# A change to a kernel

A Trainium2 kernel in raw Bass. Each change is traced through the code before it is run; then its result is given, and at the end why.

## The inputs

From the reference program:

~~~python
D_MODEL = 1024
BATCH = 1
SEQ = 256
DEPTH = 1
HEAD_DIM = 64
DSA_GROUPS = ((128, 1), (512, 4), (2048, 16))
DSA_HEADS_PER_GROUP = 4
DSA_HEADS = DSA_HEADS_PER_GROUP * len(DSA_GROUPS)
MOBA_HEADS = 8
MOBA_BLOCK = 256
MOBA_TOPK = 3
MOBA_Q_CHUNK = 64
D_FF = ((8 * D_MODEL // 3 + 127) // 128) * 128
DSA_WIDTH = DSA_HEADS * HEAD_DIM
MOBA_WIDTH = MOBA_HEADS * HEAD_DIM
DSA_OUT = DSA_HEADS_PER_GROUP * HEAD_DIM
IN_WIDTH = 3 * DSA_WIDTH + 3 * MOBA_WIDTH + 2 * D_MODEL
EPS = 1e-6
NEG = -1e30
f32 = jnp.float32
DEPTH_2 = 2
N_Q_A = 16
N_KV_A = 2
GROUP_A = N_Q_A // N_KV_A
WINDOW = 128
BLOCK = 128
N_H_B = 16
ROT_DIM = HEAD_DIM // 4
ROPE_THETA = 500000.0
D_FF_2 = -(-8 * D_MODEL // (3 * 256)) * 256
N_MIXERS = 2
N_A = (DEPTH_2 + 1) // 2
N_B = DEPTH_2 // 2
QKV_A = (N_Q_A + 2 * N_KV_A) * HEAD_DIM
QKV_B = 3 * N_H_B * HEAD_DIM
_drawn_inputs = setup_inputs
def setup_inputs(seed=0):
    out = dict(first_inputs(seed))
    for name, value in second_inputs(seed + 1).items():
        if name != "x":
            out[name + "_2"] = value
    return out
def setup_inputs(seed=0):
    import zlib
    import numpy as np
    out = dict(_drawn_inputs(seed))
    spreads = {}
    factors = {'norm_ffn1': 5.695,
     'norm_mix': 6.612,
     'norm_ffn2': 7.26,
     'norm_final': 2.768,
     'ada_b_2': 3.764,
     'norm1_g_2': 4.204,
     'q_norm_a_2': 8.0,
     'k_norm_a_2': 8.0,
     'sinks_a_2': 32.297,
     'norm2_g_2': 6.08}
    for name, (base, spread) in spreads.items():
        noise = np.random.default_rng([zlib.crc32(name.encode()), seed]).standard_normal(out[name].shape)
        drawn = base * np.exp(spread * noise) if base else spread * noise
        out[name] = __import__('jax').numpy.asarray(drawn.astype(out[name].dtype))
    for name, factor in factors.items():
        out[name] = (out[name] * factor).astype(out[name].dtype)
    return out
~~~

## The kernel

This version passes the check below. Parts that the changes do not touch are left out, as marked.

~~~python
from contextlib import ExitStack
import numpy as np
import concourse.bass as bass
from concourse import mybir
F32 = mybir.dt.float32
F32R = mybir.dt.float32r
I32 = mybir.dt.int32
ALU = mybir.AluOpType
ACT = mybir.ActivationFunctionType
AX = mybir.AxisListType
P = 128
T = 256
D = 1024
C = D // P
# ... lines 15 to 18 left out
RING = 3
# ... lines 20 to 23 left out
ADA_N = 6 * D // ADA
ADA_UNITS = ADA_N * C
# ... lines 26 to 29 left out
STAGES = [("ffn0", FFN_UNITS), ("w_in", 23), ("w_up", 3), ("w_out", 4), ("ffn1", FFN_UNITS),
          ("qkv_a", 5), ("wo_a", 4), ("ffn2", FFN_UNITS), ("qkv_b", 12), ("wo_b", 4), ("ffn3", FFN_UNITS)]
BASE, TOTAL = {}, 0
for _name, _n in STAGES:
    BASE[_name] = TOTAL
# ... lines 35 to 50 left out
def constants():
# ... lines 52 to 69 left out
    for i, ok in enumerate(groups):
# ... lines 71 to 77 left out
def head_rows(h):
    return slice((h % 2) * HD, (h % 2) * HD + HD)
def attention_jobs_1():
    jobs = []
    sa, sb = slopes(12), slopes(8)
    for i in range(4):
        segs = [(h // 2, 6 + h // 2, 12 + h // 2, head_rows(h), head_rows(h), head_rows(h), 1 + g, -8.0 * sa[h])
                for g, h in enumerate((i, 4 + i, 8 + i))]
# ... lines 86 to 97 left out
GQA_STEPS = [(), (), (0,), (1, 2), (3, 4), (5, 6, 7, 8, 9, 10)]
# ... lines 99 to 102 left out
def attention_jobs_2():
    jobs = []
    for m in range(8):
        segs = []
        for h in (2 * m, 2 * m + 1):
            kv = h // 8
            segs.append((m, K_DUP + kv, 9, head_rows(h), slice(kv * HD, kv * HD + HD), head_rows(h), 0, 1.0))
        jobs.append((False, segs, m))
    return jobs
def program(nc, inp, out):
    with ExitStack() as ctx:
        def sb(name, shape, dt=F32):
            return ctx.enter_context(nc.sbuf_tensor(name, shape, dt))
        def sem(name):
            return ctx.enter_context(nc.semaphore(name))
# ... lines 118 to 120 left out
        xT = sb("xT", [P, C, T])
        h_hi_t = sb("h_hi_t", [P, C, T], F32R)
        h_lo_t = sb("h_lo_t", [P, C, T], F32R)
        ada_raw = sb("ada_raw", [P, 3, ADA])
        ada_acc = sb("ada_acc", [P, 6 * D])
# ... lines 126 to 128 left out
        mod = sb("mod", [P, 2, 48])
        mod_g = sb("mod_g", [P, 2, 2, C])
        cond = sb("cond", [P, C])
# ... lines 132 to 143 left out
        z_buf = overlay("z_buf", 46 * T, [P, 4, 2, SEG])
        sp_buf = overlay("sp_buf", 46 * T + 8 * SEG, [P, 2, 2, SEG])
        hid = overlay("hid", 0, [P, 2, 512])
        hid_hi = overlay("hid_hi", 1024, [P, 2, 512], F32R)
        hid_lo = overlay("hid_lo", 2048, [P, 2, 512], F32R)
        silu_g = overlay("silu_g", 3072, [P, 2, 512])
        tmp = overlay("tmp", 46 * T, [P, C, T])
        rstd = overlay("rstd", 46 * T + UNIT, [P, T])
        std = overlay("std", 46 * T + UNIT + T, [P, T])
        x_in = overlay("x_in", 0, [P, 2, D])
        vec_in = overlay("vec_in", 2 * D, [P, 2, P])
        out_sb = overlay("out_sb", 0, [P, 2, D])
        qk_sq = overlay("qk_sq", 24 * T, [P, 10, T])
        rope = overlay("rope", 36 * T, [P, 6, T])
        rot_g = overlay("rot_g", 34 * T, [P, 2, P])
        pos_i = overlay("pos_i", 42 * T, [P, T], I32)
        ps = ctx.enter_context(nc.psum_tensor("ps", [P, 8, 512], F32))
        ident, ones = const[:, C_IDENT:C_IDENT + P], const[:, C_ONES:C_ONES + P]
        block_ones, rot = const[:, C_BLOCK:C_BLOCK + P], const[:, C_ROT:C_ROT + P]
        tri = const[:, C_TRI:C_TRI + P]
        eps = const[:, C_EPS:C_EPS + 1]
        def qk_tiles(g):
            return slice(8, 9) if g == 0 else slice(2 * g - 2, 2 * g)
        def dist(i):
            return const[:, C_DIST + i * SEG:C_DIST + (i + 1) * SEG]
        w_loaded = [sem(f"w_loaded{i}") for i in range(RING)]
        ada_loaded = [sem(f"ada_loaded{i}") for i in range(3)]
        hi_ready, lo_ready, unit_done = sem("hi_ready"), sem("lo_ready"), sem("unit_done")
        ada_used = sem("ada_used")
        const_in, dist_in, mask2_in = sem("const_in"), sem("dist_in"), sem("mask2_in")
        x_loaded, vec_loaded = sem("x_loaded"), sem("vec_loaded")
        cond_in, sinks_in, pos_in = sem("cond_in"), sem("sinks_in"), sem("pos_in")
        vec_ps, vec_ready, cond_ready = sem("vec_ps"), sem("vec_ready"), sem("cond_ready")
        x_ps, x_new = sem("x_ps"), sem("x_new")
        sq_ready, ss_done, std_ready = sem("sq_ready"), sem("ss_done"), sem("std_ready")
        rstd_ready, t_ready = sem("rstd_ready"), sem("t_ready")
        h_hi, h_lo = sem("h_hi"), sem("h_lo")
        silu_done, hid_done, hidhi_done, hidlo_done = (sem("silu_done"), sem("hid_done"), sem("hidhi_done"),
                                                       sem("hidlo_done"))
        acc_done = sem("acc_done")
        proj_out = sem("proj_out")
        vt_done, v_ready = sem("vt_done"), sem("v_ready")
        mod_ps, mod_sum, mod_done, modg_done = sem("mod_ps"), sem("mod_sum"), sem("mod_done"), sem("modg_done")
        up_done = sem("up_done")
        gates_ready, merge_a, merge_b, merge_m = sem("gates_ready"), sem("merge_a"), sem("merge_b"), sem("merge_m")
        qk_ss, qk_std, qk_rstd, rot_ready = sem("qk_ss"), sem("qk_std"), sem("qk_rstd"), sem("rot_ready")
        qk_rot, qk_sin, qk_cos, k_sum = sem("qk_rot"), sem("qk_sin"), sem("qk_cos"), sem("k_sum")
        qk_done, k_dup = sem("qk_done"), sem("k_dup")
        rope_v, rope_s, rope_a = sem("rope_v"), sem("rope_s"), sem("rope_a")
        out_ps, out_ready, stored = sem("out_ps"), sem("out_ready"), sem("stored")
        A = [{n: sem(f"at{k}_{n}") for n in ("scores", "moved", "max", "nmax", "exp", "sink", "sum", "rcp",
                                             "probs", "turned", "copied", "pv", "out")} for k in (1, 2)]
        S = {n: sem(f"st_{n}") for n in ("z", "zm", "abs", "e", "ln", "sp", "c", "ex", "a", "pv", "out")}
        block = ctx.enter_context(nc.Block())
        def wait(eng, s, n):
            if not isinstance(n, int) or n > 0:
                eng.wait_ge(s, n)
        def ffn_gate(f, p):
            u0 = BASE[f"ffn{f}"]
            return u0 if isinstance(p, int) and p == 0 else p * 3 + (u0 - 1)
        def ffn_down(f, p):
            u0 = BASE[f"ffn{f}"]
            return u0 + FFN_UNITS - 1 if isinstance(p, int) and p == PAIRS - 1 else p * 3 + (u0 + 4)
        def ffn_slots(f, first):
            u0 = BASE[f"ffn{f}"]
            return [(u0 + k) % RING for k in ((0, 1, 2) if first else (2, 3, 4))]
        LOOPED = (PAIRS - 3) // 2
# ... lines 211 to 217 stand in the diff
                else:
                    sp.wait_ge(lo_ready, u - (RING - 1))
                n = src.shape[1]
                sp.dma_start(raw[:, slot, :].rearrange("p (c n) -> p c n", c=n), src).then_inc(w_loaded[slot], 16)
            def columns(name, first):
                w = inp[name].rearrange("(c p) n -> p c n", p=P)
                return w[:, :, bass.ds(first, T)]
            def rows(name, first):
                w = inp[name].rearrange("(c p) n -> p c n", p=P)
                return w[:, bass.ds(first, 2), :]
            def ffn(f):
                names = ("ffn1_gate", "ffn1_up", "ffn1_down"), ("ffn2_gate", "ffn2_up", "ffn2_down"), \
                    ("w_gate_0", "w_up_0", "w_down_0"), ("w_gate_1", "w_up_1", "w_down_1")
                gate, up, down = names[f]
                def pair(p, first=False):
                    g, u, d = ffn_slots(f, first)
                    load(ffn_gate(f, p), g, columns(gate, p * T))
                    load(ffn_gate(f, p) + 1, u, columns(up, p * T))
                    if not first:
                        load(ffn_down(f, p - 1), d, rows(down, (p - 1) * 2))
                pair(0, True)
                pair(1)
                with sp.Fori(0, LOOPED) as i:
                    pair(i * 2 + 2)
                    pair(i * 2 + 3)
                pair(PAIRS - 1)
# ... lines 244 to 250 left out
            with sp.Fori(0, 3) as i:
# ... lines 252 to 255 left out
            for j, (name, k) in enumerate((("w_up_a", 0), ("w_up_b", 0), ("w_up_b", 2))):
                load(BASE["w_up"] + j, (BASE["w_up"] + j) % RING, rows(name, k))
            run("w_out", "w_out", 0, 4)
            sp.wait_ge(merge_m, 4)
            sp.dma_start(pos_i[:, :], inp["positions"].partition_broadcast(P)).then_inc(pos_in, 16)
            ffn(1)
            sp.wait_ge(A[0]["moved"], 8)
            sp.dma_start(const[:, C_DIST:C_DIST + 2 * SEG], inp["masks"]).then_inc(mask2_in, 16)
            for n in range(5):
                u = BASE["qkv_a"] + n
                load(u, u % RING, columns("wqkv_a", D if n == 0 else (n - 1) * T))
            run("wo_a", "wo_a", 0, 4)
            ffn(2)
            for n in range(12):
                u = BASE["qkv_b"] + n
                load(u, u % RING, columns("wqkv_b", D * (n % 3) + T * (n // 3)))
            run("wo_b", "wo_b", 0, 4)
            ffn(3)
            for t in range(2):
                sp.wait_ge(out_ready, 2 * (t + 1))
                sp.dma_start(out[t * P:(t + 1) * P, :], out_sb[:, t, :]).then_inc(stored, 16)
            sp.wait_ge(stored, 32)
        @block.gpsimd
        def _(pool):
            for layer in range(2):
                w = inp[f"ada_w_{layer}"].rearrange("(p k) n -> p (k n)", p=P)
# ... lines 282 to 292 left out
        def _(act):
            act.dma_start(const[:, 0:C_DIST], inp["const"][:, 0:C_DIST]).then_inc(const_in, 16)
            act.dma_start(vec_in[0:66, 0, :], inp["gains"]).then_inc(vec_loaded, 16)
            act.dma_start(vec_in[0:96, 1, :], inp["ada_b"].rearrange("(a b) -> a b", b=P)).then_inc(vec_loaded, 16)
            act.dma_start(cond[:, :], inp["c"].rearrange("(p k) -> p k", k=C)).then_inc(cond_in, 16)
            act.dma_start(const[:, C_DIST:], inp["const"][:, C_DIST:]).then_inc(dist_in, 16)
            act.dma_start(sinks[:, :], inp["sinks"].partition_broadcast(P)).then_inc(sinks_in, 16)
# ... lines 300 to 346 left out
            def norm(n, shift=None, in_place=False, squared=0, then=None):
                for i in range(squared, 4):
                    squares(n, i)
                if squared < 4:
                    sqrt_table()
                act.wait_ge(ss_done, n + 1)
                act.activation(std[:, :], ps[:, 0, 0:T], ACT.Sqrt, bias=eps, scale=1.0 / D).then_inc(std_ready, 1)
                if in_place:
                    return
                base, t0 = H_BASE[f"norm{n}"], 8 * (n - (n > 3))
                for c in range(C):
                    act.wait_ge(t_ready, t0 + c + 1)
                    if shift is None:
                        act.activation(h_hi_t[:, c, :], tmp[:, c, :], ACT.Copy).then_inc(h_hi, 1)
                    else:
                        act.activation(h_hi_t[:, c, :], tmp[:, c, :], ACT.Identity, bias=shift[:, c:c + 1]) \
                            .then_inc(h_hi, 1)
                if then is not None:
                    hi(then + RING, then % RING)
# ... lines 366 to 375 left out
            def attention(k, jobs):
# ... lines 377 to 412 left out
                def step(t):
                    if 0 <= t - 2 < len(jobs):
                        copy_probs(t - 2)
                    if t < len(jobs):
                        exps(t)
                    if t >= 3:
                        copy_y(t - 3)
                return step
            def stick():
# ... lines 422 to 438 left out
                def step(t):
                    if t < 8:
                        log_sum(t)
                    if 0 <= t - 3 < 8:
                        copy_y(t - 3)
                for n in range(12):
                    u = BASE["qkv_b"] + n
# ... lines 446 to 454 left out
                    if t is not None:
                        step(t)
                for t in range(len(STICK_AFTER), 11):
                    if t - 2 < 8:
                        weights(t - 2)
                    step(t)
# ... lines 461 to 467 left out
            def qk_root(g):
                act.wait_ge(qk_ss, g + 1)
                if g == 0:
                    act.activation(qk_sq[:, 9, :], ps[:, SUM_BANKS[g], 0:T], ACT.Sqrt, bias=eps, scale=1.0 / HD) \
                        .then_inc(qk_std, 1)
                else:
                    act.activation(q_rstd[:, :, 4 * g - 4:4 * g], ps[:, SUM_BANKS[g], 0:8].rearrange(
                        "p (t h) -> p t h", t=2), ACT.Sqrt, bias=eps, scale=1.0 / HD).then_inc(qk_std, 1)
            def duplicate_k():
                act.wait_ge(qk_done, 1)
                for kv in range(2):
                    for half in range(2):
                        i = act.activation(qkv[half * HD:half * HD + HD, K_DUP + kv, :],
# ... lines 481 to 495 left out
            norm(0, squared=4, then=-1)
# ... lines 497 to 499 left out
            norm(1, then=BASE["w_in"] - 1)
# ... lines 501 to 509 left out
            step = attention(0, attention_jobs_1())
            for n in range(9, 23):
# ... lines 512 to 515 left out
                copy_out("w_in", n, W_IN_BANKS[n], ACT.Sigmoid if n >= 18 else ACT.Copy)
                if DSA_FIRST <= n < DSA_FIRST + 11:
                    step(n - DSA_FIRST)
                if n == 18:
                    act.wait_ge(proj_out, 18)
                    act.activation(qkv[:, 30:36, :], qkv[:, 30:36, :], ACT.Sigmoid).then_inc(gates_ready, 1)
            for j in range(2):
                hi(BASE["w_up"] + j + RING, (BASE["w_up"] + j) % RING)
            for c in range(C):
                act.wait_ge(merge_m, c // 2 + 1)
                act.activation(h_hi_t[:, c, :], qkv[:, 30 + c, :], ACT.Copy).then_inc(h_hi, 1)
            hi(BASE["w_up"] + 2 + RING, (BASE["w_up"] + 2) % RING)
            project("w_out", 2)
            norm(2, squared=4, then=BASE["ffn1"] - 1)
            ffn(1)
            norm(3, in_place=True)
            norm(4, shift=mod[:, 0, 0:8], then=BASE["qkv_a"] - 1)
            step = attention(1, attention_jobs_2())
            for n in range(6):
                if n < 5:
                    u = BASE["qkv_a"] + n
                    act.wait_ge(unit_done, u + 1)
                    two = ps[:, n % 2, :].rearrange("p (c n) -> p c n", c=2)
                    t = qk_tiles(n)
                    act.activation(qk_sq[:, t, :], two[:, 0:t.stop - t.start, :], ACT.Square)
                    act.activation(qkv[:, t.start:t.start + 2, :], two, ACT.Copy).then_inc(proj_out, 1)
                    if n < 2:
# ... lines 543 to 558 stand in the diff
            project("wo_a", 5)
            norm(5, shift=mod[:, 0, 24:32], squared=4, then=BASE["ffn2"] - 1)
            ffn(2)
            norm(6, shift=mod[:, 1, 0:8], then=BASE["qkv_b"] - 1)
            stick()
            project("wo_b", 7)
            norm(7, shift=mod[:, 1, 24:32], squared=4, then=BASE["ffn3"] - 1)
            ffn(3)
        @block.vector
        def _(dve):
            V = nc.vector
            def lo(u, slot):
                if isinstance(u, int):
                    if u >= TOTAL:
                        return
                dve.wait_ge(hi_ready, u + 1)
                V.tensor_tensor(w_lo[:, slot, :], raw[:, slot, :], w_hi[:, slot, :].bitcast(F32), ALU.subtract) \
                    .then_inc(lo_ready, 1)
            def ada(n, slot, j, k, layer_start=False, loop=None):
                if loop is None:
                    dve.wait_ge(ada_loaded[slot], 16 * (n // 3 + 1))
                else:
                    i, first = loop
                    dve.wait_ge(ada_loaded[slot], i * 32 + 16 * (first // 3 + 1))
                acc = ada_acc[:, j * ADA:(j + 1) * ADA]
                col = cond[:, k:k + 1] if isinstance(k, int) else cond[:, bass.ds(k, 1)]
                if layer_start:
# ... lines 586 to 589 left out
            def ffn(f):
                def pair(p, par, ada_first=None, loop=None):
# ... lines 592 to 594 left out
                    def ahead(k, slot):
                        lo(ug + (k + RING), slot if loop is not None else (ug + k) % RING)
# ... lines 597 to 637 left out
                for b in range(4):
# ... lines 639 to 646 left out
                    else:
                        for c in (2 * b, 2 * b + 1):
                            gated_add(c, 4 + b, mod[:, f - 2, 40 + c:41 + c])
# ... lines 650 to 652 left out
            def norm(n, gain, shift=None, in_place=False, then=None):
                dve.wait_ge(std_ready, n + 1)
                V.reciprocal(rstd[:, :], std[:, :]).then_inc(rstd_ready, 1)
                dve.wait_ge(rstd_ready, n + 1)
                dve.wait_ge(x_new, X_AFTER[X_BEFORE_NORM[n]])
                def scaled(c):
                    i = V.scalar_tensor_tensor((xT if in_place else tmp)[:, c, :], xT[:, c, :], gain[:, c:c + 1],
                                               rstd[:, :], ALU.mult, ALU.mult)
                    i.then_inc(x_new if in_place else t_ready, 1)
                if in_place:
                    for c in range(C):
                        scaled(c)
                    return
                scaled(0)
                scaled(1)
                for c in range(C):
                    if c + 2 < C:
                        scaled(c + 2)
                    dve.wait_ge(h_hi, H_BASE[f"norm{n}"] + c + 1)
                    V.scalar_tensor_tensor(h_lo_t[:, c, :], tmp[:, c, :], 0.0 if shift is None else shift[:, c:c + 1],
                                           h_hi_t[:, c, :].bitcast(F32), ALU.add, ALU.subtract).then_inc(h_lo, 1)
                if then is not None:
                    lo(then + RING, then % RING)
# ... lines 676 to 681 left out
            def mod_part(layer, j):
                bank = 0 if (layer, j) == (1, 0) else 4
                part = slice(MOD_TILES * j, MOD_TILES * (j + 1))
                dve.wait_ge(mod_ps, 3 * layer + j + 1)
                V.tensor_reduce(mod[:, layer, part], ps[:, bank:bank + 4, :].rearrange("p b (t n) -> p (b t) n", t=4),
# ... lines 687 to 689 left out
                V.tensor_tensor(mod[:, layer, part], mod[:, layer, part], bias, ALU.add).then_inc(mod_done, 1)
            def gains(layer, which, gain):
                dve.wait_ge(mod_done, 3 * layer + 2 * which + 1)
                scale = mod[:, layer, 8 + 24 * which:16 + 24 * which]
                V.scalar_tensor_tensor(mod_g[:, layer, which, :], scale, 1.0, gain, ALU.add, ALU.mult) \
                    .then_inc(modg_done, 1)
            def turned_values(count, tile, bank):
                dve.wait_ge(vt_done, count + 1)
                V.tensor_copy(qkv[:, tile:tile + 2, :], ps[:, bank, :].rearrange("p (c n) -> p c n", c=2)) \
                    .then_inc(v_ready, 1)
            def attention(k, jobs):
                a = A[k]
                def front(j):
# ... lines 703 to 708 left out
                    for s in range(n):
                        if k == 1:
                            for tt, cols in enumerate((slice(0, P), slice(P, SEG))):
# ... lines 712 to 744 left out
                def back(j):
# ... lines 746 to 748 left out
                    step = 2 if joint else 1
# ... lines 750 to 753 left out
                    V.reciprocal(stat[:, b, 0:4:step], stat[:, b, 8:12:step]).then_inc(a["rcp"], 1)
# ... lines 755 to 766 left out
            def merge():
# ... lines 768 to 781 left out
                for j in range(2):
                    lo(BASE["w_up"] + j + RING, (BASE["w_up"] + j) % RING)
# ... lines 784 to 796 left out
                lo(BASE["w_up"] + 2 + RING, (BASE["w_up"] + 2) % RING)
            def angles():
# ... lines 799 to 804 left out
                for i, scale in enumerate((vec_t[:, 64:65], vec_t[:, 65:66])):
# ... lines 806 to 824 left out
                half = 3.1415925
                chain(V.tensor_scalar(rope[:, 3, :], rope[:, 2, :], half, -half, ALU.min, ALU.max))
# ... lines 827 to 831 left out
            def qk_rope(g):
                t = qk_tiles(g)
                n = t.stop - t.start
                gain = vec_t[:, 65:66] if g == 0 else vec_t[:, 64:65]
                dve.wait_ge(rope_a, 2)
                cos = rope[:, 0:1, :].broadcast_to([P, n, T])
                sin = rope[:, 1:2, :].broadcast_to([P, n, T])
                dve.wait_ge(qk_rot, g + 1)
                V.tensor_tensor(qk_sq[:, t, :], ps[:, ROT_BANKS[g], 0:n * T].rearrange("p (c n) -> p c n", c=n), sin,
                                ALU.mult).then_inc(qk_sin, 1)
                V.scalar_tensor_tensor(qkv[:, t, :], qkv[:, t, :], gain, cos, ALU.mult, ALU.mult).then_inc(qk_cos, 1)
                dve.wait_ge(qk_std, g + 1)
                root = qk_sq[:, 9, :] if g == 0 else q_rstd[:, :, 4 * g - 4:4 * g]
                V.reciprocal(root, root).then_inc(qk_rstd, 1)
                dve.wait_ge(qk_sin, g + 1)
                dve.wait_ge(qk_cos, g + 1)
                i = V.tensor_tensor(qkv[:, t, :], qkv[:, t, :], qk_sq[:, t, :], ALU.add)
                if g == 0:
                    i.then_inc(k_sum, 1)
                    dve.wait_ge(k_sum, 1)
                    dve.wait_ge(qk_rstd, 1)
                    i = V.tensor_tensor(qkv[:, 8, :], qkv[:, 8, :], qk_sq[:, 9, :], ALU.mult)
                i.then_inc(qk_done, 1)
            def stick():
# ... lines 856 to 863 left out
                def softplus(j):
                    dve.wait_ge(S["ln"], j + 1)
                    V.scalar_tensor_tensor(sp_buf[:, j % 2], z_buf[:, j % 4], 0.0, sp_buf[:, j % 2],
                                           ALU.max, ALU.add).then_inc(S["sp"], 1)
# ... lines 868 to 871 left out
                def step(t):
                    if 0 <= t - 2 < 8:
                        exponent(t - 2)
                    if 0 <= t - 1 < 8:
                        softplus(t - 1)
                    if t < 8:
                        masked(t)
                for n in range(12):
                    u = BASE["qkv_b"] + n
                    if n in STICK_AFTER:
                        step(STICK_AFTER.index(n))
                    lo(u + RING, u % RING)
# ... lines 884 to 886 left out
                for t in range(len(STICK_AFTER), 11):
                    step(t)
# ... lines 889 to 894 left out
            lo(0, 0)
# ... lines 896 to 899 left out
            norm(0, vec_t[:, 0:8])
            for u in range(1, RING):
                lo(u, u)
            dve.wait_ge(cond_ready, 1)
            ffn(0)
            norm(1, vec_t[:, 8:16], then=BASE["w_in"] - 1)
            for j in range(3):
                lo(BASE["w_in"] + j + RING, (BASE["w_in"] + j) % RING)
                for m in (30 + 2 * j, 31 + 2 * j):
                    ada(m, m % 3, m % ADA_N, m // ADA_N)
            with dve.Fori(0, 2) as i:
                for s in range(3):
                    lo(i * 3 + (BASE["w_in"] + 3 + s + RING), (BASE["w_in"] + s) % RING)
# ... lines 913 to 917 left out
            for n in range(9, 23):
# ... lines 919 to 925 left out
                lo(BASE["w_in"] + n + RING, (BASE["w_in"] + n) % RING)
# ... lines 927 to 929 left out
                if n in (15, 16):
                    turned_values(n - 12, 2 * n - 4, SCORES + 2)
            merge()
            for j in range(4):
                u = BASE["w_out"] + j
                dve.wait_ge(unit_done, u + 1)
                V.tensor_tensor(xT[:, 2 * j:2 * j + 2, :], xT[:, 2 * j:2 * j + 2, :],
                                ps[:, j, :].rearrange("p (c n) -> p c n", c=2), ALU.add).then_inc(x_new, 1)
                if j < 3:
                    lo(u + RING, u % RING)
                    mod_part(0, j)
            norm(2, vec_t[:, 16:24], then=BASE["ffn1"] - 1)
            gains(0, 0, vec_t[:, 32:40])
            gains(0, 1, vec_t[:, 48:56])
            ffn(1)
            norm(3, vec_t[:, 24:32], in_place=True)
            dve.wait_ge(modg_done, 2)
            norm(4, mod_g[:, 0, 0, :], shift=mod[:, 0, 0:8], then=BASE["qkv_a"] - 1)
            dve.wait_ge(sinks_in, 16)
            dve.wait_ge(mask2_in, 16)
            front, back = attention(1, attention_jobs_2())
            for n in range(6):
                u = BASE["qkv_a"] + min(n, 4)
                if n < 2:
                    lo(u + RING, u % RING)
                if n == 1:
# ... lines 956 to 971 stand in the diff
            for j in range(4):
                u = BASE["wo_a"] + j
                dve.wait_ge(unit_done, u + 1)
                for c in (2 * j, 2 * j + 1):
                    gated_add(c, 4 + j, mod[:, 0, 16 + c:17 + c])
                if j < 3:
                    lo(u + RING, u % RING)
# ... lines 979 to 986 stand in the diff
                u = BASE["wo_b"] + j
                dve.wait_ge(unit_done, u + 1)
                for c in (2 * j, 2 * j + 1):
                    gated_add(c, j, mod[:, 1, 16 + c:17 + c])
                if j < 3:
                    lo(u + RING, u % RING)
                if j == 0:
                    mod_part(1, 2)
                    gains(1, 1, vec_t[:, 56:64])
            dve.wait_ge(modg_done, 4)
            norm(7, mod_g[:, 1, 1, :], shift=mod[:, 1, 24:32], then=BASE["ffn3"] - 1)
            ffn(3)
            for b in range(4):
                dve.wait_ge(out_ps, b + 1)
                V.tensor_copy(out_sb[:, b // 2, (b % 2) * 512:(b % 2 + 1) * 512], ps[:, b, :]).then_inc(out_ready, 1)
        @block.tensor
        def _(pe):
            TE = nc.tensor
            def three(dst, slot, cols, x_hi, x_lo, start, last):
                wh, wl = w_hi[:, slot, cols], w_lo[:, slot, cols]
                TE.matmul(dst, wh, x_hi, start=start, stop=False, skip_group_check=True)
                TE.matmul(dst, wh, x_lo, start=False, stop=False, skip_group_check=True)
                return TE.matmul(dst, wl, x_hi, start=False, stop=last, skip_group_check=True)
            def pair_unit(u, slot, bank, h_base=None):
                pe.wait_ge(lo_ready, u + 1)
                for c in range(C):
                    if h_base is not None:
                        pe.wait_ge(h_lo, h_base + c + 1)
                    for m in range(2):
                        i = three(ps[:, bank, m * T:(m + 1) * T], slot, slice(c * T + m * P, c * T + m * P + P),
                                  h_hi_t[:, c, :], h_lo_t[:, c, :], c == 0 and m == 0, c == C - 1)
                i.then_inc(unit_done, 1)
            def rows_unit(u, slot, bank, x_hi, x_lo, first, last):
                pe.wait_ge(lo_ready, u + 1)
                for k in range(2):
                    for n in range(C):
                        i = three(ps[:, bank + n // 2, (n % 2) * T:(n % 2 + 1) * T], slot,
                                  slice(k * D + n * P, k * D + n * P + P), x_hi(k), x_lo(k),
                                  first and k == 0 and n % 2 == 0, last and k == 1)
                i.then_inc(unit_done, 1)
            def ffn(f, h_base):
# ... lines 1028 to 1054 left out
                for b in range(4):
                    for k in range(2):
                        for n in (2 * b, 2 * b + 1):
                            i = three(ps[:, 4 + b, (n % 2) * T:(n % 2 + 1) * T], u % RING,
                                      slice(k * D + n * P, k * D + n * P + P), hid_hi[:, 0, k * T:(k + 1) * T],
                                      hid_lo[:, 0, k * T:(k + 1) * T], False, k == 1)
                    i.then_inc(acc_done if b < 3 else unit_done, 1)
            def norm(n):
                for i in range(4):
                    pe.wait_ge(sq_ready, 4 * n + i + 1)
                    for c in (2 * i, 2 * i + 1):
                        m = TE.matmul(ps[:, 0, 0:T], ones, tmp[:, c, :], start=(c == 0), stop=(c == C - 1))
                m.then_inc(ss_done, 1)
            def values(tiles, bank):
                for k in range(0, len(tiles), 2):
                    for e, t in enumerate(tiles[k:k + 2]):
                        for jt in range(2):
                            m = TE.transpose(ps[:, bank + k // 2, e * T + jt * P:e * T + jt * P + P],
                                             qkv[:, t, jt * P:(jt + 1) * P], ident)
                    m.then_inc(vt_done, 1)
            def mod_part(layer, j, bank=4):
                if j == 0:
                    pe.wait_ge(ada_used, ADA_UNITS * (layer + 1))
                else:
                    pe.wait_ge(mod_sum, 3 * layer + j)
                for t in range(MOD_TILES):
                    n = MOD_TILES * j + t
                    m = TE.transpose(ps[:, bank + t // 4, (t % 4) * P:(t % 4 + 1) * P],
                                     ada_acc[:, n * P:(n + 1) * P], ident)
                m.then_inc(mod_ps, 1)
            def attention(k, jobs):
                a = A[k]
                def scores(j):
                    if k == 0:
                        pe.wait_ge(proj_out, 9 if j < 4 else 9 + j)
                    else:
                        pe.wait_ge(qk_done, 2 + j // 2)
                        pe.wait_ge(k_dup, 1)
                    wait(pe, a["moved"], j)
                    for s, (q, kt, _, rows_, _, _, _, _) in enumerate(jobs[j][1]):
                        TE.matmul(ps[:, SCORES + s, 0:P], qkv[rows_, q, 0:P], qkv[rows_, kt, 0:P], start=True,
                                  stop=True, skip_group_check=True)
                        m = TE.matmul(ps[:, SCORES + s, P:SEG], qkv[rows_, q, P:T], qkv[rows_, kt, :], start=True,
                                      stop=True, skip_group_check=True)
                    m.then_inc(a["scores"], 1)
# ... lines 1100 to 1105 stand in the diff
                            m = TE.transpose(ps[:, TURNED + s, blk * P:(blk + 1) * P],
                                             soft[:, b, s, blk * P:(blk + 1) * P], ident)
                    m.then_inc(a["turned"], 1)
                def pv(j):
                    joint, segs, _ = jobs[j]
                    pe.wait_ge(v_ready, 6 if k == 1 else 3 if j < 4 else 5)
                    pe.wait_ge(a["copied"], j + 1)
                    wait(pe, a["out"], j + 1 - len(PV[k]))
                    if k == 1 and j < 2:
                        pe.wait_ge(proj_out, 28)
                    bank = PV[k][j % len(PV[k])]
                    for s, seg in enumerate(segs):
                        at_, v = 0 if joint else s * T, seg[2]
                        TE.matmul(ps[:, bank, at_:at_ + T], qkv[:, v, 0:P], probT[:, s, 0:T],
                                  start=(s == 0), stop=False, skip_group_check=True)
                        m = TE.matmul(ps[:, bank, at_ + P:at_ + T], qkv[:, v, P:T], probT[:, s, T:SEG], start=False,
                                      stop=(s == len(segs) - 1 or not joint), skip_group_check=True)
                    m.then_inc(a["pv"], 1)
                def step(t):
                    if t < len(jobs):
                        scores(t)
                    if 0 <= t - 3 < len(jobs):
                        pv(t - 3)
                    if 0 <= t - 2 < len(jobs):
                        turn(t - 2)
                return step
            def qk_products(g):
# ... lines 1133 to 1137 left out
                for e, c in enumerate(range(*qk_tiles(g).indices(9))):
# ... lines 1139 to 1148 left out
                for e, c in enumerate(range(*qk_tiles(g).indices(9))):
# ... lines 1150 to 1152 left out
            def stick():
# ... lines 1154 to 1163 left out
                def c(j):
                    pe.wait_ge(S["sp"], j + 1)
# ... lines 1166 to 1172 left out
                def pv(j):
                    pe.wait_ge(S["a"], j + 1)
                    pe.wait_ge(v_ready, 6 + j // 2 + 1)
# ... lines 1176 to 1179 left out
                        m = TE.matmul(ps[:, 5, s * T + P:(s + 1) * T], qkv[:, 16 + j, P:T], z_buf[:, j % 4, s, T:SEG],
                                      start=False, stop=True, skip_group_check=True)
                    m.then_inc(S["pv"], 1)
                def turn_v(g):
                    pe.wait_ge(proj_out, 28 + 3 * g + 3)
                    wait(pe, v_ready, 6 + g)
                    values([16 + 2 * g, 17 + 2 * g], 6)
                def step(t):
                    if t < 8:
                        z(t)
                    if 0 <= t - 1 < 8:
                        c(t - 1)
                    if 0 <= t - 3 < 8:
                        pv(t - 3)
                for n in range(12):
                    u = BASE["qkv_b"] + n
                    if n == 1:
                        pe.wait_ge(mod_sum, 5)
                    if n >= 2:
                        pe.wait_ge(proj_out, 28 + n - 1)
                    pair_unit(u, u % RING, STREAM_BANKS[n % 2], H_BASE["norm6"] if n == 0 else None)
                    if n in STICK_AFTER:
                        step(STICK_AFTER.index(n))
                    if n in (4, 7, 10):
                        turn_v(n // 3 - 1)
                turn_v(3)
# ... lines 1206 to 1213 stand in the diff
                if c % 2:
                    m.then_inc(x_ps, 1)
            norm(0)
            pe.wait_ge(vec_loaded, 16 * 2)
            TE.transpose(ps[:, 4, 0:66], vec_in[0:66, 0, :], ident[0:66, 0:66])
            TE.transpose(ps[:, 4, P:P + 96], vec_in[0:96, 1, :], ident[0:96, 0:96]).then_inc(vec_ps, 1)
            ffn(0, H_BASE["norm0"])
            norm(1)
            for j in range(3):
                u = BASE["w_in"] + j
                pair_unit(u, u % RING, j, H_BASE["norm1"] if j == 0 else None)
            with pe.Fori(0, 2) as i:
                for s in range(3):
                    u0 = BASE["w_in"] + 3 + s
                    pe.wait_ge(proj_out, i * 3 + (s + 1))
                    pair_unit(i * 3 + u0, u0 % RING, s)
            step = attention(0, attention_jobs_1())
            for n in range(9, 23):
                u = BASE["w_in"] + n
                before = max(m for m in range(n) if W_IN_BANKS[m] == W_IN_BANKS[n])
                pe.wait_ge(proj_out, before + 1)
                if n == 22:
                    pe.wait_ge(A[0]["moved"], 8)
                pair_unit(u, u % RING, W_IN_BANKS[n])
                if DSA_FIRST <= n < DSA_FIRST + 11:
                    step(n - DSA_FIRST)
                if n == 9:
                    pe.wait_ge(proj_out, 9)
                    values([12, 13, 14, 15, 16, 17], 5)
                if n in (15, 16):
                    pe.wait_ge(proj_out, n - 1)
# ... lines 1245 to 1252 stand in the diff
                pe.wait_ge(h_lo, H_BASE["y1"] + first + 2)
                if j == 1:
                    pe.wait_ge(proj_out, 23)
                if j < 2:
                    rows_unit(u, u % RING, 4 if j == 0 else 0, lambda k: h_hi_t[:, first + k, :],
                              lambda k: h_lo_t[:, first + k, :], True, j == 0)
                    continue
                pe.wait_ge(lo_ready, u + 1)
                for b in range(4):
                    for k in range(2):
                        for n in (2 * b, 2 * b + 1):
                            i = three(ps[:, b, (n % 2) * T:(n % 2 + 1) * T], u % RING,
                                      slice(k * D + n * P, k * D + n * P + P), h_hi_t[:, y_tile(6, first + k), :],
                                      h_lo_t[:, y_tile(6, first + k), :], False, k == 1)
                    i.then_inc(up_done if b < 3 else unit_done, 1)
            for j in range(4):
                u = BASE["w_out"] + j
                pair_unit(u, u % RING, j, H_BASE["merged"] if j == 0 else None)
                if j < 3:
                    mod_part(0, j)
            norm(2)
            ffn(1, H_BASE["norm2"])
            norm(3)
            norm(4)
            step = attention(1, attention_jobs_2())
            for n in range(6):
                if n < 5:
                    u = BASE["qkv_a"] + n
                    if n >= 2:
                        pe.wait_ge(proj_out, 23 + n - 1)
                    pair_unit(u, u % RING, n % 2, H_BASE["norm4"] if n == 0 else None)
                if n == 1:
                    qk_products(0)
# ... lines 1286 to 1295 stand in the diff
            norm(5)
            ffn(2, H_BASE["norm5"])
            pe.wait_ge(mod_sum, 4)
            norm(6)
            mod_part(1, 1)
            stick()
            for j in range(4):
                u = BASE["wo_b"] + j
                pair_unit(u, u % RING, j, H_BASE["y3"] if j == 0 else None)
                if j == 0:
                    mod_part(1, 2)
            norm(7)
            ffn(3, H_BASE["norm7"])
            pe.wait_ge(x_new, X_AFTER["ffn3"])
            for t in range(2):
                for c in range(C):
                    m = TE.transpose(ps[:, 2 * t + c // 4, (c % 4) * P:(c % 4 + 1) * P], xT[:, c, t * P:(t + 1) * P],
                                     ident)
                    if c % 4 == 3:
                        m.then_inc(out_ps, 1)
def kernel(**inputs):
    import concourse.bacc as _bacc
    from concourse.bass_utils import run_bass_kernel_spmd as _run
    def arr(name, i=None):
        a = np.asarray(inputs[name])
        return np.ascontiguousarray(a if i is None else a[i])
    arrays = {"x": arr("x", 0), "c": arr("c_2", 0), "positions": arr("positions_2", 0),
# ... lines 1323 to 1337 left out
    inp = {name: nc.dram_tensor(f"in_{name}", a.shape, mybir.dt.from_np(a.dtype), kind="ExternalInput").ap()
           for name, a in arrays.items()}
    out = nc.dram_tensor("out_x", (T, D), F32, kind="ExternalOutput").ap()
    program(nc, inp, out)
    r = _run(nc, [{f"in_{name}": a for name, a in arrays.items()}], core_ids=[0])
    return r.results[0]["out_x"].reshape(1, T, D)
~~~

## The check

Each version is built for the chip and then run in the instruction-level simulator with its race detector on. The run must end, and the outputs must be finite and agree with the reference within bounds. A version can fail by a data race, a semaphore race, a deadlock, NaN or inf, wrong values, a read of memory that it has not written, or a refusal by the build. The simulator fills memory that was never written with NaN and refuses most reads of bytes that still belong to an earlier tile. The race detector takes semaphore waits and drains, with what follows from them, as order. Queue order serves between TensorE's matmuls and transposes, except in the row-tile case below; on another engine it does not order a compute instruction's write after an earlier compute instruction's read, whatever the distance. It also counts as data races, when nothing orders them, two engines on one PSUM bank and 32-partition quadrant, reads included; two matmuls from different row tiles of one tiling mode into one bank and quadrant; and two Pool instructions in which different Q7 cores both read or both write the same 16 partitions, the cores being counted from each operand's start partition. A wait on an engine's compute instruction covers its earlier compute instructions. Most reads of SBUF or PSUM bytes last written under another tensor's name are refused, padding included.

## Change 1, to the kernel above

~~~diff
--- before.py
+++ after.py
@@ -211,7 +211,9 @@
         ADA_PER = 3
         @block.sync
         def _(sp):
-            sp.dma_start(x_in[:, :, :], inp["x"].rearrange("(t p) d -> p t d", p=P)).then_inc(x_loaded, 16)
+            for half in (slice(0, D // 2), slice(D // 2, D)):
+                sp.dma_start(x_in[:, :, half], inp["x"].rearrange("(t p) d -> p t d", p=P)[:, :, half]) \
+                    .then_inc(x_loaded, 16)
             def load(u, slot, src):
                 if isinstance(u, int):
                     wait(sp, lo_ready, u - RING + 1)
@@ -543,16 +545,17 @@
                         hi(u + RING, u % RING)
                 if n == 1:
                     qk_root(0)
-                for t in GQA_STEPS[n]:
+                for k, t in enumerate(GQA_STEPS[n]):
                     step(t)
+                    if k == 0 and n < 5:
+                        qk_root(n)
                     if t == 7:
                         hi(u + RING, u % RING)
                     for c in (range(3) if t == 5 else (t - 3,) if t > 5 else ()):
                         act.wait_ge(A[1]["out"], c + 1)
                         act.activation(h_hi_t[:, c, :], qkv[:, c, :], ACT.Copy).then_inc(h_hi, 1)
-                if 1 <= n < 5:
-                    qk_root(n)
                 if n == 1:
+                    qk_root(1)
                     duplicate_k()
                 if 2 <= n < 4:
                     hi(u + RING, u % RING)
@@ -956,16 +959,18 @@
                     qk_rope(0)
                     dve.wait_ge(vt_done, 6)
                     V.tensor_copy(qkv[:, 9, :], ps[:, 5, 0:T]).then_inc(v_ready, 1)
-                for t in GQA_STEPS[n]:
+                if n == 1:
+                    qk_rope(1)
+                for k, t in enumerate(GQA_STEPS[n]):
                     if t < 8:
                         front(t)
                     if 0 <= t - 1 < 8:
                         back(t - 1)
+                    if k == 0 and n < 5:
+                        qk_rope(n)
                     if t == 8:
                         lo(u + RING, u % RING)
                     split_lo("y2", lambda c: qkv[:, c, :], 8, range(3) if t == 6 else (t - 4,) if t > 6 else ())
-                if 1 <= n < 5:
-                    qk_rope(n)
                 if 2 <= n < 4:
                     lo(u + RING, u % RING)
             split_lo("y2", lambda c: qkv[:, c, :], 8, (7,))
@@ -979,8 +984,9 @@
             norm(5, mod_g[:, 0, 1, :], shift=mod[:, 0, 24:32], then=BASE["ffn2"] - 1)
             ffn(2)
             dve.wait_ge(modg_done, 3)
-            norm(6, mod_g[:, 1, 0, :], shift=mod[:, 1, 0:8], then=BASE["qkv_b"] - 1)
+            norm(6, mod_g[:, 1, 0, :], shift=mod[:, 1, 0:8])
             mod_part(1, 1)
+            lo(BASE["qkv_b"] - 1 + RING, (BASE["qkv_b"] - 1) % RING)
             stick()
             dve.wait_ge(mod_done, 5)
             for j in range(4):
@@ -1100,6 +1106,8 @@
                 def turn(j):
                     b = j % 3
                     pe.wait_ge(a["probs"], j + 1)
+                    if k == 0 and j == 0:
+                        pe.wait_ge(v_ready, 3)
                     wait(pe, a["copied"], j)
                     for s in range(len(jobs[j][1])):
                         for blk in range(3):
@@ -1206,8 +1214,9 @@
                 for t in range(len(STICK_AFTER), 11):
                     step(t)
             pe.wait_ge(const_in, 16)
-            pe.wait_ge(x_loaded, 16)
             for c in range(C):
+                if c % (C // 2) == 0:
+                    pe.wait_ge(x_loaded, 16 if c == 0 else 32)
                 for t in range(2):
                     m = TE.transpose(ps[:, c // 2, (c % 2) * T + t * P:(c % 2) * T + (t + 1) * P],
                                      x_in[:, t, c * P:(c + 1) * P], ident)
@@ -1245,8 +1254,6 @@
                     if n == 16:
                         pe.wait_ge(v_ready, 4)
                     values([2 * n - 4, 2 * n - 3], SCORES + 2)
-                if n == 10:
-                    pe.wait_ge(v_ready, 3)
             for j in range(3):
                 u = BASE["w_up"] + j
                 first = (0, 2, 4)[j]
@@ -1286,10 +1293,12 @@
                     values([9], 5)
                 if n == 4:
                     pe.wait_ge(proj_out, 23 + 4)
-                for t in GQA_STEPS[n]:
+                for t in GQA_STEPS[n][:1]:
                     step(t)
                 if 1 <= n < 5:
                     qk_products(n)
+                for t in GQA_STEPS[n][1:]:
+                    step(t)
             for j in range(4):
                 u = BASE["wo_a"] + j
                 pair_unit(u, u % RING, 4 + j, H_BASE["y2"] if j == 0 else None)
~~~

### Trace

1. Hunks in order.
 - sync: the single load of `x_in` becomes two column halves, each with `.then_inc(x_loaded, 16)`.
 - scalar: `qk_root(n)` moves behind the first GQA step of `n`; `qk_root(1)` goes before `duplicate_k()`.
 - vector: `qk_rope(1)` goes before the steps, and `qk_rope(n)` behind the first step.
 - vector: norm 6 loses `then=`; the same `lo(...)` follows `mod_part(1, 1)`.
 - tensor `turn`: waits for `v_ready` 3 when `k == 0 and j == 0`.
 - tensor start: waits for `x_loaded` 16 at c=0 and 32 at c=4.
 - tensor w_in loop: the `v_ready` 3 wait at n == 10 goes.
 - tensor GQA loop: `qk_products(n)` goes between the first step and the rest.

2. Shapes of the split load. `half` is 0:512, then 512:1024; both sides are [128, 2, 512] with a contiguous last dim. Partitions sit in dim 0 of `x_in`, so the SBUF side is legal. Transposes for c=0..3 read `x_in[:, t, c * P:(c + 1) * P]`, columns 0..511, the first half; c=4..7 read 512..1023, the second. The data split matches the wait split if "16" means "first half landed" and "32" means "both landed".

3. Does 16 mean that? The two `sp.dma_start` calls are consecutive in the printed lines, with no wait between them, so both are in flight. Each adds 16 to the one semaphore `x_loaded`. The Trainium skill, on why a DMA increments its semaphore by 16, says that participating engines finish independently and each posts its own +1, and that when two DMAs in flight share a semaphore an intermediate threshold can pass on the later one's early completions. With 128 partitions each DMA spreads over 16 engines. Suppose 15 engines finish the first half and one of them also finishes its second-half part: the count is 16 with one share of columns 0..511 still missing. Then `pe.wait_ge(x_loaded, 16 if c == 0 else 32)` at c=0 passes and `TE.transpose` reads `x_in` too early.

4. Does the SP queue order them? The skill's DMA page, on HWDGE ordering, says completion is not FIFO per issuing engine, and nothing orders DMAs across the 16 engines. So some of the second DMA's +1s may land before the last of the first's. The wait for 16 can be met by either increment, and nothing printed closes that. The wait for 32 is sound, since 32 is the whole sum. The old code had one DMA and one wait for 16, which was unambiguous.

5. Contrast with other shared semaphores. `vec_loaded` also takes two DMAs, but its printed reader waits for `16 * 2`, the full sum. `stored` is waited for at 32, also the full sum. `w_loaded[slot]` is per slot, and each load waits for `lo_ready` of the slot's previous unit first. None of these waits in the middle of two outstanding DMAs as `x_loaded` now does.

6. GQA order, checked for a deadlock. `GQA_STEPS` is (), (), (0,), (1,2), (3,4), (5..10).
 - n=1: tensor runs `qk_products(0)` and `qk_products(1)` with no step. Scalar runs `qk_root(0)`, `qk_root(1)`, then `duplicate_k()`, which waits for `qk_done` 1. Vector runs `qk_rope(0)` and `qk_rope(1)`. Both roots precede the wait for `qk_done`, so there is no cycle.
 - n=2: tensor `scores(0)` needs `qk_done` 2 and `k_dup` 1, both from n=1. Then `qk_products(2)` feeds `qk_root(2)` and `qk_rope(2)`, which stand behind `exps(0)` and `front(0)`; those need scores(0), but nothing of `qk_products(2)`.
 - n=3: `scores(1)`, `qk_products(3)`, then `scores(2)`, needing `qk_done` 3 from `qk_rope(2)` at n=2. Vector runs `front(1)`, `back(0)`, `qk_rope(3)`, and `back(0)` needs exps(0), already issued.
 - n=4: `scores(3)` needs 3. `pv(0)` needs `copied` 1, from `copy_probs(0)` in scalar step 2 at n=3. After `qk_products(4)`, `scores(4)` needs `qk_done` 4, from `qk_rope(3)`.
 - n=5: scores(6) needs 5, from `qk_rope(4)` at n=4. At n=5 `n < 5` bars a sixth root or rope.

 The semaphores `qk_ss`, `qk_std` and `qk_done` still advance in order of g, as `g + 1` expects. The new loop variable `k` is not read later in the printed parts of those blocks, and `attention` holds its own parameter `k`.

7. PSUM banks around `qk_products`: the waits in it and the values of `SUM_BANKS`, `ROT_BANKS`, `TURNED` and `PV` are left out, so a conflict there can be neither shown nor excluded.

8. The `v_ready` wait. The values of 12..17 go to banks 5, 6 and 7, read by vector copies. The wait for 3 now sits before the transposes of `turn(0)`, reached at `step(2)`. Whether an earlier write touches 5..7 depends on `W_IN_BANKS` and `SCORES`, left out. `pv(0)` in `step(3)` already waits for 3, and its producer needs only `vt_done`, so no cycle appears.

9. The moved `lo`. It still converts unit `BASE["qkv_b"] + 2` before `stick()` begins with unit +3, so the order of `lo_ready` holds. Vector now waits for `mod_ps` 5 first; tensor's `mod_part(1, 1)` follows `norm(6)` and precedes `stick()`, needing `mod_sum` 4 and no converted unit. That closes it.

10. Weighing: the fault of steps 3 and 4 lies at the very start, before any GQA work. It is a wait for 16 that the increments of two unordered DMAs can meet, on every schedule in which both are outstanding. The early read of `x_in` is its consequence; the ambiguous wait itself is the kind named as a semaphore race. The remaining hunks show no printed fault. The forecast is a failure by semaphore race on `x_loaded`.

Verdict before the run: it fails with a semaphore race (chance of passing: 6 in 100).

### Result

The version failed with a semaphore race.

~~~text
SemaphoreRace: PE (I-3672) waits for semaphore $113 x_loaded >= 16, which can be met by SP (I-71) (incremented it to 16) and also by SP (I-72) (incremented it to 32): on hardware the wait may pass after either.
~~~

## Trying a fix

Steps 3 and 4 found this: PE (I-3672) is the wait for `x_loaded` 16 at c=0, and SP (I-71) and SP (I-72) are the two halves. Each half needs its own semaphore, so that 16 names the first half alone; the split then stays.

~~~diff
--- before.py
+++ after.py
@@ -172,5 +172,5 @@
         ada_used = sem("ada_used")
         const_in, dist_in, mask2_in = sem("const_in"), sem("dist_in"), sem("mask2_in")
-        x_loaded, vec_loaded = sem("x_loaded"), sem("vec_loaded")
+        x_loaded, x_late, vec_loaded = sem("x_loaded"), sem("x_late"), sem("vec_loaded")
         cond_in, sinks_in, pos_in = sem("cond_in"), sem("sinks_in"), sem("pos_in")
         vec_ps, vec_ready, cond_ready = sem("vec_ps"), sem("vec_ready"), sem("cond_ready")
@@ -212,7 +212,7 @@
         @block.sync
         def _(sp):
-            for half in (slice(0, D // 2), slice(D // 2, D)):
+            for half, landed in ((slice(0, D // 2), x_loaded), (slice(D // 2, D), x_late)):
                 sp.dma_start(x_in[:, :, half], inp["x"].rearrange("(t p) d -> p t d", p=P)[:, :, half]) \
-                    .then_inc(x_loaded, 16)
+                    .then_inc(landed, 16)
             def load(u, slot, src):
                 if isinstance(u, int):
@@ -1217,5 +1217,5 @@
             for c in range(C):
                 if c % (C // 2) == 0:
-                    pe.wait_ge(x_loaded, 16 if c == 0 else 32)
+                    pe.wait_ge(x_loaded if c == 0 else x_late, 16)
                 for t in range(2):
                     m = TE.transpose(ps[:, c // 2, (c % 2) * T + t * P:(c % 2) * T + (t + 1) * P],
~~~

Each semaphore now has one DMA and one full count, 16, so c=0 waits exactly for columns 0..511 and c=4 for the rest. One semaphore is added; the limit is likely not reached. The larger risk is a hidden PSUM race from the moved `qk_products` or the moved `v_ready` wait, whose bank tables are left out. Passing is more likely than not. Chance of passing: 80 in 100.

The patched version passed the check.

The run confirms that one semaphore per half cures the fault; it did not run on a chip. No order beyond the split is added, nothing of the change is given up, and no printed line shows the slip elsewhere. "Each half needs its own semaphore" is too strong: an SP wait for 16 between the loads would also serve, at the cost of their overlap. The other hunks passed together; none was tested alone.

## Why change 1 failed

For a wait for at least a count, an increment it did not count is safe when ordered after the wait, or after the increments it counted. The second half's increment was neither. The Trainium skill's DMA page is the source for completion not being FIFO per issuing engine.

The original kernel had one load and one wait for 16. A chip could be harmed too: c = 0..3 could read bytes not yet landed.

The trace in hindsight. The forecast of the trace was right. Steps 3 and 4 decided it, and they hold.

Steps 7 and 8 left bank conflicts open because `SUM_BANKS`, `ROT_BANKS`, `W_IN_BANKS` and `SCORES` are not printed. The patched version keeps the moved `qk_products`, `qk_root`, `qk_rope`, `v_ready` wait and `lo`, and the check objects to none of them. The trace named no second fault.

To carry over. When one DMA is split into several on the same semaphore so that a consumer can start earlier, check each wait below the full sum: while the DMAs are in flight together, of that semaphore's counts only the sum tells which bytes have landed, and for an earlier start on one piece, with all of them in flight, a semaphore that only that piece increments serves; the remaining pieces may share one that is waited for at their full sum.
